# A change to a kernel

A Trainium2 kernel in raw Bass. Each change is traced through the code before it is run; then its result is given, and at the end why.

## The inputs

From the reference program:

~~~python
D_MODEL = 1024
BATCH = 1
SEQ = 256
DEPTH = 1
GRID_W = 64
CTX_LEN = 256
RMS_EPS = 1e-6
SHORT_CONV = 3
D_HYENA = 512
HYENA_ORDER = 2
HYENA_EMB_BANDS = 16
HYENA_EMB_DIM = 1 + 2 * HYENA_EMB_BANDS
HYENA_FILTER_HIDDEN = 64
HYENA_DECAY_TARGET = 1e-2
HYENA_MIN_DECAY = math.log(HYENA_DECAY_TARGET) / 1.5
HYENA_MAX_DECAY = math.log(HYENA_DECAY_TARGET) / 0.3
MLSTM_HEADS = 4
MLSTM_HEAD_DIM = 128
D_MLSTM = MLSTM_HEADS * MLSTM_HEAD_DIM
MLSTM_CHUNK = 128
N_BRANCHES = 2
HY_COLS = (HYENA_ORDER + 1) * D_HYENA
ML_COLS = 4 * D_MLSTM
GATE_COLS = 4 * MLSTM_HEADS
MERGE_COLS = N_BRANCHES * D_MODEL
ML_START = HY_COLS
GATE_START = ML_START + ML_COLS
MERGE_START = GATE_START + GATE_COLS
D_IN_PROJ = MERGE_START + MERGE_COLS
N_EXPERTS = 16
EC_CAPACITY_FACTOR = 2
D_FF_EXPERT = 2 * D_MODEL
DEPTH_2 = 2
HEAD_DIM = 64
ATTN_GROUPS = ((128, 1), (512, 4), (2048, 16))
N_GROUPS = len(ATTN_GROUPS)
HEADS_PER_GROUP = 6
N_ATTN_HEADS = N_GROUPS * HEADS_PER_GROUP
def setup_inputs(seed=0):
    out = dict(first_inputs(seed))
    for name, value in second_inputs(seed + 1).items():
        if name != "x":
            out[name + "_2"] = value
    return out
def setup_inputs(seed=0):
    import zlib
    import numpy as np
    out = dict(_drawn_inputs(seed))
    spreads = {}
    factors = {'b_ada': 3.164,
     'norm_mix_g': 8.0,
     'norm_ffn_g': 38.953,
     'hy_f_b1': 8.0,
     'hy_f_w2': 2.803,
     'hy_f_b2': 7.081,
     'hy_f_w3': 2.897,
     'ml_norm_g': 64.0,
     'rel_bias_2': 8.0,
     'b_in_2': 8.0,
     'ctx': 8.0,
     'c_ctx': 8.0,
     'b_in': 4.856,
     'ml_conv': 8.0,
     'w_branch_ml': 2.889,
     'final_norm_g': 2.704}
    for name, (base, spread) in spreads.items():
        noise = np.random.default_rng([zlib.crc32(name.encode()), seed]).standard_normal(out[name].shape)
        drawn = base * np.exp(spread * noise) if base else spread * noise
        out[name] = __import__('jax').numpy.asarray(drawn.astype(out[name].dtype))
    for name, factor in factors.items():
        out[name] = (out[name] * factor).astype(out[name].dtype)
    return out
~~~

## The kernel

This version passes the check below. Parts that the changes do not touch are left out, as marked.

~~~python
from contextlib import ExitStack
import numpy as np
import concourse.bass as bass
from concourse import mybir
F32 = mybir.dt.float32
F32R = mybir.dt.float32r
ACT = mybir.ActivationFunctionType
ALU = mybir.AluOpType
AX = mybir.AxisListType
P = 128
T = 256
D = 1024
KD = D // P
DEPTH_2 = 2
RING = 4
XRING = 6
SLOT = 4096
# ... lines 18 to 30 left out
QK_A, V_A, QK_R, V_R, G_R, GATE_2 = 0, 2304, 3456, 5504, 7552, 9600
RH = 4
# ... lines 33 to 37 left out
C_ADA, C_NMIX, C_NFFN, C_BIN, C_BMERGE = 0, 48, 56, 64, 92
D_HYC, D_MLC, D_MLG, D_C, D_CC, D_HSKIP = 0, 36, 60, 64, 72, 80
E_QKA, E_QKR, E_GG = 0, 18, 34
QKR_AT = (3, 3, 2, 0, 0, 0)
VR_AT = (0, 0, 0, 2, 1, 1)
AHEAD = 2
class Units:
    def __init__(self):
        self.first, self.engine, self.count, self.per = {}, [], [], {"A": 0, "V": 0}
    def add(self, name, n, engines="V"):
        self.first[name] = len(self.engine)
        for i in range(n):
            e = engines[i % len(engines)]
            self.per[e] += 1
            self.engine.append(e)
            self.count.append(self.per[e])
    def freed_before(self, u, v):
        for w in range(u + 1, v):
            if self.engine[w] == self.engine[u]:
                self.count[w] -= 1
        self.count[u] = self.count[v] - 1
    def at(self, name, i=0):
        return self.first[name] + i
def norm_units(units, name, turned, early):
# ... lines 62 to 66 left out
    if turned:
        units.add(f"{turned}.1", 2, "V")
def layer_units(units, l):
    if l == 0:
# ... lines 71 to 83 stand in the diff
    units.add(f"attn{l}.{HPG - 1}", 1, "V")
    units.add(f"yaT{l}", 2, "V")
    units.add(f"rs{l}.0", 1, "V")
    for h in range(RH):
# ... lines 88 to 107 stand in the diff
    u.add("packs", 2)
    u.add("sin1", 1)
# ... lines 110 to 161 left out
def kernel_program(nc, a, k, out):
    U = plan_units()
    with ExitStack() as ctx:
        def sb(name, cols, rows=P):
            return ctx.enter_context(nc.sbuf_tensor(name + "_sb", [rows, cols], F32))
        def sem(name):
            return ctx.enter_context(nc.semaphore(name))
        bank = [ctx.enter_context(nc.psum_tensor(f"bank{i}", [P, 512], F32)) for i in range(8)]
        arena_r = {}
        with ExitStack() as places:
            def part_tensor(name, cols):
                return places.enter_context(nc.sbuf_tensor(name + "_parts", [P, cols], F32R))
            ring_r, hT_r, at = part_tensor("ring", RING * SLOT), part_tensor("hT", KD * T), 0
# ... lines 175 to 186 left out
        colC = sb("colC", 2 * P)
        sm = sb("sm", 640)
        rel_table = nc.dram_tensor("rel_table", (AH, P, 384), F32, kind="Internal").ap()
        def region(off, *dims):
            n = int(np.prod(dims))
            v = arena[:, off:off + n]
            if len(dims) == 2:
                return v.rearrange("p (a b) -> p a b", a=dims[0])
            if len(dims) == 3:
                return v.rearrange("p (a b c) -> p a b c", a=dims[0], b=dims[1])
            if len(dims) == 4:
                return v.rearrange("p (a b c d) -> p a b c d", a=dims[0], b=dims[1], c=dims[2])
            return v
        def parts(off, k):
            base = max(o for o in arena_r if o <= off)
            return arena_r[base][:, off - base:off - base + k * T].rearrange("p (k t) -> p k t", k=k)
# ... lines 203 to 265 left out
        qka = region(0, 18, T)
        va = region(4608, 2, AH * AD)
        relB = region(6912, AH, T)
        qkr = region(11520, 16, T)
# ... lines 270 to 277 left out
        yr = region(0, 2, 2048)
        merged2 = region(8704, 8, T)
        ln1 = region(11520, 2, D)
        ln2 = region(13568, 2, D)
        gates2 = region(15616, 16, T)
# ... lines 283 to 291 stand in the diff
        distmask = arena[0:AH, 21536:21920]
        onehot = arena[0:32, 21920:22304]
# ... lines 294 to 341 left out
        names = """x_landed packs_landed tables_landed filt_landed small_landed cst_set x_norm ctx_norm filt_sum sin_arg1
            sin_arg2 sin1_ready sin2_ready silu_c cols_ready conv_done qk_ready vaug_ones lf_ready
            m_ready softplus_arg softplus_l w_row_arg w_row inter_arg inter_rows w_arg w_exp hm_ready
            y_spec merged_ready bc_diag dve_step act_step var_ready sqrt_ready unit_done freed_act
# ... lines 346 to 353 stand in the diff
        half_landed = [sem(f"half{i}_landed") for i in range(RING)]
        def w_cols(w, c0, width):
# ... lines 356 to 373 left out
        for c0, last in ((0, U.at("hy0", 1)), (512, U.at("hy1", 1)), (1024, U.at("hy2", 1)),
                         (ML0 + 1536, U.at("o", 1)),
                         (MERGE0, U.at("mergeA", 1)), (MERGE0 + 512, U.at("mergeA", 3)),
                         (MERGE0 + 1024, U.at("merge0", 1)), (MERGE0 + 1536, U.at("merge1", 1))):
# ... lines 378 to 397 left out
        halves, half_at, n_part = [], {}, 0
        def add_half(key, src, unit, part=False):
            nonlocal n_part
            half_at.setdefault(key, len(halves))
            n_part += part
            halves.append((src, tuple(src.shape[1:]), unit, n_part if part else None))
# ... lines 404 to 410 left out
        def columns(w, c0, width):
            return w.rearrange("(k p) c -> p k c", p=P)[:, :, c0:c0 + width]
        for l in range(DEPTH_2):
            w2 = a["w_in_2"][l]
# ... lines 415 to 444 stand in the diff
        def halves_by(name, i=0):
            return sum(h[2] <= U.at(name, i) for h in halves)
# ... lines 447 to 456 left out
        def wait_emptied(eng, name, n=None):
            last = {}
            i0 = U.first[name]
            total = n
            if total is None:
                later = [f for f in U.first.values() if f > i0]
                total = (min(later) if later else len(U.engine)) - i0
            for u in range(i0, i0 + total):
                last[U.engine[u]] = U.count[u]
            for e, v in last.items():
                eng.wait_ge(freed[e], v)
        block = ctx.enter_context(nc.Block())
        @block.sync
        def _(sp):
            def load(n, parts):
                for (off, size), src in parts:
                    o = (n % RING) * SLOT + off
                    dst = ring[:, o:o + size]
                    if len(src.shape) == 3:
                        dst = dst.rearrange("p (k c) -> p k c", k=src.shape[1])
                    sp.dma_start(dst, src).then_inc(landed[n % RING], 16)
            for dst, src in first_loads:
                sp.dma_start(dst, src).then_inc(s["packs_landed"], 16)
            for dst, src in filter_loads:
                sp.dma_start(dst, src).then_inc(s["filt_landed"], 16)
            for dst, src in window_loads:
                sp.dma_start(dst, src).then_inc(s["x_landed"], 16)
# ... lines 484 to 570 left out
                g.tensor_tensor(low, half(n)[0], high.bitcast(F32), ALU.subtract).then_inc(s["lo_ready"], 1)
        @block.scalar
        def _(act):
            A = nc.scalar
            chain = [0]
            def link(ins):
                chain[0] += 1
                ins.then_inc(s["act_step"], 1)
                act.wait_ge(s["act_step"], chain[0])
            def take(name, i=0):
                u = U.at(name, i)
                assert U.engine[u] == "A", name
                act.wait_ge(s["unit_done"], u + 1)
                return bank[u % 8]
            def give(ins):
                ins.then_inc(s["freed_act"], 1)
# ... lines 587 to 655 left out
            for d in range(2):
                ins = A.activation(rw(5)[:, d * T:(d + 1) * T], rw(1)[:, d * T:(d + 1) * T], ACT.Exp,
                                   bias=rsm[:, 2 + d:3 + d])
# ... lines 659 to 662 left out
            for d in range(2):
                A.activation(rw(0)[:, d * T:(d + 1) * T], rw(4)[:, d * T:(d + 1) * T], ACT.Exp, scale=-1.0,
                             bias=rsm[:, 4 + d:5 + d])
# ... lines 666 to 689 left out
            def merge_gates(name, n, g0):
                for i in range(n):
                    b = take(name, i)
                    for j in range(2):
                        m = g0 + 2 * i + j
                        ins = A.activation(gates[:, m], b[:, j * T:(j + 1) * T], ACT.Sigmoid,
                                           bias=colA[:, C_BMERGE + m:C_BMERGE + m + 1])
# ... lines 697 to 712 left out
            act.wait_ge(s["soft_arg"], 1)
            A.activation(affn.rearrange("p t e -> p (t e)"), affn.rearrange("p t e -> p (t e)"), ACT.Exp).then_inc(s["aff_exp"], 1)
            give(A.copy(bc5[:, 0:512], take("bc5", 0)[:]))
            def expert(e):
                act.wait_ge(s["slots_used"], e * PER_EXPERT + 4)
                A.activation(sact, bank[0][:], ACT.Silu).then_inc(s["a_read"], 1)
                act.wait_ge(s["slots_used"], e * PER_EXPERT + 12)
                A.copy(ysb, bank[0][:, 0:T]).then_inc(s["y_evac"], 1)
# ... lines 721 to 724 left out
            def high_parts(count):
                for n in range(high_made[0], min(count, len(halves))):
                    act.wait_ge(half_landed[n % RING], 16 * (n // RING + 1))
                    A.copy(half(n, ring_r)[1], half(n)[0]).then_inc(s["hi_ready"], 1)
# ... lines 729 to 737 stand in the diff
            def high_x(name, t):
# ... lines 739 to 745 stand in the diff
                act.wait_ge(s["var_ready"], nroot[0])
                A.activation(sm[:, 8 + t:9 + t], sm[:, 25 + 2 * t:26 + 2 * t], ACT.Sqrt,
                             bias=cst[:, 2:3]).then_inc(s["sqrt_ready"], 1)
# ... lines 749 to 754 left out
            for l in range(DEPTH_2):
                if l == 0:
# ... lines 757 to 768 stand in the diff
                        A.activation(sc[:, 0:3], sc[:, 0:3], ACT.Exp, bias=sm[:, 58:59], accum_out=sm[:, 60:61])
                        A.activation(sc[:, 3:9], sc[:, 3:9], ACT.Exp, bias=sm[:, 59:60],
# ... lines 771 to 784 stand in the diff
                for h in range(RH):
# ... lines 786 to 818 stand in the diff
        def _(dve):
            V = nc.vector
            chain = [0]
            def link(ins):
                chain[0] += 1
                ins.then_inc(s["dve_step"], 1)
                dve.wait_ge(s["dve_step"], chain[0])
            def take(name, i=0):
                u = U.at(name, i)
                assert U.engine[u] == "V", name
                dve.wait_ge(s["unit_done"], u + 1)
                return bank[u % 8]
            def give(ins):
                ins.then_inc(s["freed_dve"], 1)
            def tt(o, i0, i1, op=ALU.mult):
                return V.tensor_tensor(o, i0, i1, op)
            def stt(o, i0, sc, i1, op0, op1):
                return V.scalar_tensor_tensor(o, i0, sc, i1, op0, op1)
            def inv_root(k, var, rt, inv):
                dve.wait_ge(s["sqrt_ready"], k)
                link(V.reciprocal(inv, rt))
            b = take("packs", 0)
            V.tensor_copy(colB[:, 0:80], b[:, P:P + 80])
            V.tensor_copy(colA[:, 0:108], b[:, 0:108]).then_inc(s["freed_dve"], 1)
# ... lines 843 to 860 left out
            dve.sem_inc(s["freed_dve"], 1)
# ... lines 862 to 864 left out
            dve.sem_inc(s["freed_dve"], 1)
# ... lines 866 to 901 left out
            dve.sem_inc(s["var_ready"], 1)
# ... lines 903 to 924 left out
            dve.sem_inc(s["freed_dve"], 1)
# ... lines 926 to 981 left out
            dve.sem_inc(s["freed_dve"], 1)
            ada_columns(1)
            dve.sem_inc(s["freed_dve"], 1)
# ... lines 985 to 1010 left out
            dve.sem_inc(s["freed_dve"], 1)
# ... lines 1012 to 1014 left out
            dve.sem_inc(s["freed_dve"], 1)
# ... lines 1016 to 1030 left out
            dve.sem_inc(s["freed_dve"], 1)
# ... lines 1032 to 1046 left out
                dve.sem_inc(s["freed_dve"], 1)
# ... lines 1048 to 1075 left out
            dve.sem_inc(s["var_ready"], 1)
# ... lines 1077 to 1144 left out
                dve.sem_inc(s["var_ready"], 1)
# ... lines 1146 to 1158 left out
            dve.sem_inc(s["soft_arg"], 1)
            dve.sem_inc(s["freed_dve"], 1)
# ... lines 1161 to 1245 left out
            rms(4)
            for t in range(2):
# ... lines 1248 to 1258 stand in the diff
                    c, t = order[i]
                    b = held[c, t] = take(name, i) if i < 3 else take(f"{name}.last")
                    link(stt(b[:], x3[:, t, 512 * c:512 * c + 512], ALPHA, b[:], ALU.mult, ALU.add))
                    return V.bn_stats(bn[:, t, c], b[:])
                def normed(t, ins):
# ... lines 1264 to 1266 left out
                    dve.sem_inc(s["var_ready"], 1)
# ... lines 1268 to 1275 left out
                    for c in range(2):
# ... lines 1277 to 1281 left out
                        dve.sem_inc(s["freed_dve"], 1)
# ... lines 1283 to 1295 left out
                return v[:, 2 * i:2 * i + 2].rearrange("p k t -> p (k t)")
            def low_x(name, t, n0):
# ... lines 1298 to 1312 stand in the diff
                        low_x(f"xT{l}", t, 2 * t)
                dve.wait_ge(s["vb_landed"], 16 * (l + 1))
                for i in range(3):
                    wd = 512 if i < 2 else 128
# ... lines 1317 to 1322 stand in the diff
                        ins = V.tensor_scalar(ya[:, t, j * AD:(j + 1) * AD], b[:, t * AD:(t + 1) * AD], sm[:, 62 + t:63 + t], None, ALU.mult)
                    give(ins)
                relg = relB.rearrange("p (g j) t -> p g j t", g=NG)
                for j in range(HPG):
                    b0, b1, b2 = (take(f"score{l}.{j}", i) for i in range(3))
                    if j:
                        dve.wait_ge(s["unit_done"], U.at(f"pT{l}.{j - 1}", 2) + 1)
                    else:
                        dve.wait_ge(s["freed_dve"], U.count[U.at(f"va{l}", 5)])
# ... lines 1332 to 1337 left out
                    dve.wait_ge(s["freed_dve"], U.count[U.at(f"score{l}.{j}", 2)])
# ... lines 1339 to 1341 left out
                    dve.sem_inc(s["sc_ready"], 1)
                    if j:
                        attention_out(j - 1)
                    if j == 0:
                        dve.wait_ge(s["vr_landed"], 48 + 16 * l)
# ... lines 1347 to 1354 stand in the diff
                            tt(rm1, b2, cos2)
# ... lines 1356 to 1361 stand in the diff
                        give(tt(v, take(f"vr{l}.{j}", i)[:], v, ALU.add))
                    dve.wait_ge(s["exp_done"], HPG * l + j + 1)
                    if j:
                        dve.wait_ge(s["freed_dve"], U.count[U.at(f"attn{l}.{j - 1}")])
# ... lines 1366 to 1372 left out
                for h in range(RH):
                    b = take(f"rs{l}.{h}")
                    if h >= 2:
                        dve.wait_ge(s["unit_done"], U.at(f"ro{l}.{h - 2}", 1) + 1)
                    give(tt(pr[:, h % 2], b[:, 0:384], decay[:, h]))
                for h in range(RH):
                    for t in range(2):
                        dve.wait_ge(s["freed_act"], U.count[U.at(f"ro{l}.{h}", t)])
                        c = 2 * (2 * h + t)
                        link(V.bn_stats(bn[:, 0, 0], yr[:, t, h * 512:(h + 1) * 512]))
# ... lines 1383 to 1410 stand in the diff
                           s["x_done"], 8 * l + 4, f"x2T{l}", 8 * l + 4)
                for t in range(2):
# ... lines 1413 to 1423 stand in the diff
                           f"xT{l + 1}" if inner else None, 8 * (l + 1))
        @block.tensor
        def _(pe):
            M = nc.tensor
            def open_unit(name, i=0):
                u = U.at(name, i)
                if u >= 8:
                    v = u - 8
                    pe.wait_ge(freed[U.engine[v]], U.count[v])
                return bank[u % 8]
            def close(ins):
                ins.then_inc(s["unit_done"], 1)
            def mm(o, l, r, first=True, last=True):
                return M.matmul(o, l, r, start=first, stop=last)
# ... lines 1438 to 1693 left out
            def expert(e, last=False):
                pe.wait_ge(s["xg_copied"], e + 1)
                for c in range(8):
# ... lines 1697 to 1699 left out
                    for q in range(2):
                        kt_ = 2 * (c % 4) + q
# ... lines 1702 to 1739 left out
            def weights(n):
                pe.wait_ge(s["lo_ready"], n + 1)
                low, high = half(n, ring_r)
                return high, low
            def mm3(o, lhs, rhs, first, last):
                mm(o, lhs[0], rhs[0], first, False)
                mm(o, lhs[0], rhs[1], False, False)
# ... lines 1747 to 1752 stand in the diff
                    ins = mm3(o, both(w, slice(None), q, slice(c, c + P)), both(xT, slice(None), q), q == 0, q == nk - 1)
                return ins
            def unit_T(name, i, n, xT, nk=KD, c0=0):
                b = open_unit(name, i)
                for j in range(2):
                    ins = cols_T(b[:, j * T:(j + 1) * T], n, c0 + j * P, xT, nk)
                close(ins)
            def turn_x(name, t, count):
                for i in range(2):
                    pe.wait_ge(s["x_done"], count + 2 * t + i + 1)
# ... lines 1763 to 1767 left out
            def first_chunk_N(name, n, turned, count):
                for t in range(2):
                    b = open_unit(name, t)
                    for q in range(KD):
                        if t == 0 and q == 5:
                            turn_x(turned, 1, count)
# ... lines 1774 to 1781 stand in the diff
            def chunk_N(name, i0, n, width, xT, made=None):
                banks = [open_unit(name, i0 + t) for t in range(2)]
                steps = 2 if width == 512 else 1
                nk = KD // steps
# ... lines 1786 to 1796 stand in the diff
                    if h < steps - 1:
                        ins.then_inc(s["slots_used"], 1)
            for l in range(DEPTH_2):
                if l == 0:
                    turn_x(f"xT{l}", 0, 0)
                first_chunk_N(f"va{l}", half_at["va", l], f"xT{l}", 8 * l)
# ... lines 1803 to 1809 stand in the diff
                    if j == 0:
# ... lines 1811 to 1819 left out
                for j in range(HPG):
# ... lines 1821 to 1835 left out
                    close(mm(b[:, 0:T], q_, k_))
# ... lines 1837 to 1843 stand in the diff
                    for i in range(3):
# ... lines 1845 to 1856 left out
                wait_emptied(pe, f"qkr{l}.2")
# ... lines 1858 to 1866 left out
                for h in range(RH):
# ... lines 1868 to 1872 left out
                    b = open_unit(f"ro{l}.{h}", 1)
# ... lines 1874 to 1882 stand in the diff
                        for t in range(2):
                            ins = tr(b[:, q * T + t * P:q * T + (t + 1) * P], yr[:, t, (2 * c + q) * P:(2 * c + q + 1) * P])
                    close(ins)
                wait_emptied(pe, f"yaT{l}")
# ... lines 1887 to 1899 stand in the diff
                    b = open_unit(f"mixo{l}", 2) if t == 0 else open_unit(f"mixo{l}.last")
                    for q in range(KD):
# ... lines 1902 to 1907 left out
                        if t == 1 and q == 3:
                            ins.then_inc(s["slots_used"], 1)
                    close(ins)
# ... lines 1911 to 1917 stand in the diff
                            b = open_unit(f"hnT{l}", c)
                            for q in range(2):
# ... lines 1920 to 1926 stand in the diff
                    for q in range(2):
                        kt_ = 2 * i + q
# ... lines 1929 to 1932 left out
                    elif (t, c) == (1, 1):
                        ins.then_inc(s["slots_used"], 1)
                late = NF // 2 - 2
                for i in range(NF // 2):
                    if i < 2:
                        wait_emptied(pe, f"hnT{l}", i + 1)
                    else:
                        wait_emptied(pe, f"ffu{l}.{i}")
# ... lines 1941 to 1948 left out
def constants():
# ... lines 1950 to 1959 left out
    tt = np.linspace(0.0, 1.0, T, dtype=f)[:, None]
# ... lines 1961 to 1963 left out
    lo, hi = np.log(1e-2) / 1.5, np.log(1e-2) / 0.3
# ... lines 1965 to 2035 left out
~~~

## The check

Each version is built for the chip and then run in the instruction-level simulator with its race detector on. The run must end, and the outputs must be finite and agree with the reference within bounds. A version can fail by a data race, a semaphore race, a deadlock, NaN or inf, wrong values, a read of memory that it has not written, or a refusal by the build. The simulator fills memory that was never written with NaN and refuses most reads of bytes that still belong to an earlier tile. The race detector takes semaphore waits and drains, with what follows from them, as order. Queue order serves between TensorE's matmuls and transposes, except in the row-tile case below; on another engine it does not order a compute instruction's write after an earlier compute instruction's read, whatever the distance. It also counts as data races, when nothing orders them, two engines on one PSUM bank and 32-partition quadrant, reads included; two matmuls from different row tiles of one tiling mode into one bank and quadrant; and two Pool instructions in which different Q7 cores both read or both write the same 16 partitions, the cores being counted from each operand's start partition. A wait on an engine's compute instruction covers its earlier compute instructions. Most reads of SBUF or PSUM bytes last written under another tensor's name are refused, padding included.

## Change 1, to the kernel above

~~~diff
--- before.py
+++ after.py
@@ -71,13 +71,13 @@
         units.add(f"xT{l}.0", 2, "V")
         units.add(f"xT{l}.1", 2, "V")
     units.add(f"va{l}", 6, "V")
-    units.add(f"qka{l}", 9, "A")
+    units.add(f"qka{l}", 18, "V")
     for j in range(HPG):
         units.add(f"score{l}.{j}", 3, "V")
         if j:
             units.add(f"attn{l}.{j - 1}", 1, "V")
         if QKR_AT[j]:
-            units.add(f"qkr{l}.{j}", QKR_AT[j], "V")
+            units.add(f"qkr{l}.{j}", 2 * QKR_AT[j], "V")
         if VR_AT[j]:
             units.add(f"vr{l}.{j}", 2 * VR_AT[j], "V")
         units.add(f"pT{l}.{j}", 3, "A")
@@ -88,20 +88,20 @@
         if h < RH - 1:
             units.add(f"rs{l}.{h + 1}", 1, "V")
         units.add(f"ro{l}.{h}", 2, "A")
-    units.add(f"gate{l}", 8, "A")
+    units.add(f"gate{l}", 16, "AV")
     for c in range(8):
-        units.add(f"gr{l}.{c}", 1, "A")
+        units.add(f"gr{l}.{c}", 2, "AV")
         units.add(f"yrT{l}.{c}", 1, "V")
     units.add(f"mixA{l}", 4, "V")
-    units.add(f"mixB{l}", 4, "V")
+    units.add(f"mixB{l}", 8, "V")
     norm_units(units, f"mixo{l}", f"x2T{l}", 1)
     units.add(f"ffgn{l}", 2, "A")
     units.add(f"ffun{l}", 2, "V")
     for c in range(2, NF // 2):
-        units.add(f"ffg{l}.{c}", 1, "A")
+        units.add(f"ffg{l}.{c}", 2, "AV")
         if c == 2:
             units.add(f"hnT{l}", 2, "V")
-        units.add(f"ffu{l}.{c}", 1, "V")
+        units.add(f"ffu{l}.{c}", 2, "V")
     norm_units(units, f"down{l}", f"xT{l + 1}" if l < DEPTH_2 - 1 else None, 2)
 def plan_units():
     u = Units()
@@ -283,9 +283,12 @@
         pr = region(19712, 2, 384)
         gtmp = region(20864, 2, 512)
         hn = region(19712, 2, 512)
-        hTp = (hT_r[:].rearrange("p (k t) -> p k t", k=KD), parts(26752, KD))
+        spare = region(28800, 3, T)
+        hTp = tuple(v.rearrange("p k t -> p (k t)").rearrange("p (k s t) -> p k s t", k=KD // 2, s=2)
+                    for v in (hT_r[:].rearrange("p (k t) -> p k t", k=KD), parts(26752, KD)))
         yaTp = (parts(23936, 3), parts(10752, 3))
-        ybTp = (parts(4608, 16), parts(11520, 16))
+        ybTp = tuple(v.rearrange("p k t -> p (k t)").rearrange("p (k s t) -> p k s t", k=8, s=2)
+                     for v in (parts(4608, 16), parts(11520, 16)))
         mergedp = (parts(0, 8), parts(8704, 8))
         hFp = (parts(0, NF), parts(NF * T, NF))
         relbuf = arena[0:AH, 28712:29096]
@@ -346,8 +349,8 @@
             freed_dve rel_saved rel_ready moe_landed xn2_ready x1_ready aff_ready rank_ready sel_ready
             row_masked row_spread gathered slots_used xg_copied xg_scaled sg_copied hact a_read hT_evac
             sgT_evac y_evac scat_done acc_done lay_landed vr_landed ln1_landed ln2_landed hi_ready
-            lo_ready x_hi out_saved y_ready exp_done x_done rot_biased yr_ready sc_ready
-            soft_arg sg_turned hT_turned aff_exp vb_landed""".split()
+            lo_ready x_hi out_saved y_ready exp_done x_done yr_ready sc_ready
+            soft_arg sg_turned hT_turned aff_exp vb_landed spared folded""".split()
         s = {n: sem(n) for n in names}
         landed = [sem(f"slot{i}_landed") for i in range(RING)]
         expert_landed = [sem(f"expert{i}_landed") for i in range(XRING)]
@@ -415,30 +418,30 @@
             for i in range(3):
                 add_chunks(("va", l), w2, V_A + 512 * i, 512 if i < 2 else 128, U.at(f"va{l}", 2 * i + 1))
             for i in range(9):
-                add_half(("qka", l), columns(w2, QK_A + 256 * i, 256), U.at(f"qka{l}", i))
+                add_half(("qka", l), columns(w2, QK_A + 256 * i, 256), U.at(f"qka{l}", 2 * i + 1))
             nq = nv = 0
             for j in range(HPG):
                 for i in range(QKR_AT[j]):
-                    add_half(("qkr", l, j), columns(w2, QK_R + 256 * nq, 256), U.at(f"qkr{l}.{j}", i))
+                    add_half(("qkr", l, j), columns(w2, QK_R + 256 * nq, 256), U.at(f"qkr{l}.{j}", 2 * i + 1))
                     nq += 1
                 for i in range(VR_AT[j]):
                     add_chunks(("vr", l, j), w2, V_R + 512 * nv, 512, U.at(f"vr{l}.{j}", 2 * i + 1))
                     nv += 1
             for i in range(8):
-                add_half(("gate", l), columns(w2, GATE_2 + 256 * i, 256), U.at(f"gate{l}", i))
+                add_half(("gate", l), columns(w2, GATE_2 + 256 * i, 256), U.at(f"gate{l}", 2 * i + 1))
             for i in range(8):
-                add_half(("gr", l), columns(w2, G_R + 256 * i, 256), U.at(f"gr{l}.{i}"))
+                add_half(("gr", l), columns(w2, G_R + 256 * i, 256), U.at(f"gr{l}.{i}", 1))
             for i in range(2):
                 add_half(("mixA", l), columns(a["w_attn_proj_2"][l], 512 * i, 512), U.at(f"mixA{l}", 2 * i + 1))
             for i in range(8):
-                add_half(("mixB", l), columns(a["w_ret_proj_2"][l], P * i, P), U.at(f"mixB{l}", i // 2), i % 2 == 0)
+                add_half(("mixB", l), columns(a["w_ret_proj_2"][l], P * i, P), U.at(f"mixB{l}", i))
             for i in range(2):
                 add_chunks(("mixo", l), a["w_out_2"][l], 512 * i, 512, U.at(f"mixo{l}", 1) if i == 0 else U.at(f"mixo{l}.last"))
             add_chunks(("ffn", l), a["w_ffn_gate_2"][l], 0, 512, U.at(f"ffgn{l}", 1))
             add_chunks(("ffn", l), a["w_ffn_up_2"][l], 0, 512, U.at(f"ffun{l}", 1))
             for i in range(2, NF // 2):
-                add_half(("ff", l), columns(a["w_ffn_gate_2"][l], 256 * i, 256), U.at(f"ffg{l}.{i}"))
-                add_half(("ff", l), columns(a["w_ffn_up_2"][l], 256 * i, 256), U.at(f"ffu{l}.{i}"))
+                add_half(("ff", l), columns(a["w_ffn_gate_2"][l], 256 * i, 256), U.at(f"ffg{l}.{i}", 1))
+                add_half(("ff", l), columns(a["w_ffn_up_2"][l], 256 * i, 256), U.at(f"ffu{l}.{i}", 1))
             for i in range(NF // 2):
                 src = a["w_ffn_down_2"][l][2 * P * i:2 * P * (i + 1)].rearrange("(k p) c -> p k c", p=P)
                 add_half(("down", l), src, U.at(f"down{l}.last"), i < NF // 2 - 1)
@@ -729,9 +732,26 @@
                 high_made[0] = max(high_made[0], count)
             root(4, sm[:, 8:10], sm[:, 4:6])
             nroot = [4]
+            folds = [0]
             def take2(name, i=0):
                 high_parts(halves_by(name, i) + AHEAD)
                 return take(name, i)
+            def set_aside(name, i, c=None):
+                high_parts(halves_by(name, 2 * i + 1) + AHEAD)
+                for j in range(2):
+                    u, n = U.at(name, 2 * i + j), folds[0]
+                    folds[0] += 1
+                    act.wait_ge(s["unit_done"], u + 1)
+                    if n >= 3:
+                        act.wait_ge(s["folded"], n - 2)
+                    A.activation(spare[:, n % 3], bank[u % 8][:, T:2 * T], ACT.Identity,
+                                 bias=0.0 if c is None else colC[:, c + j:c + j + 1]).then_inc(s["spared"], 1)
+            def take_folded(name, i=0, c=None):
+                set_aside(name, i, c)
+                u = U.at(name, 2 * i)
+                assert U.engine[u] == "A", name
+                act.wait_ge(s["folded"], folds[0])
+                return bank[u % 8]
             def next_root(n):
                 nroot[0] += 1
                 root(nroot[0], sm[:, 8:8 + n], sm[:, 0:n])
@@ -739,7 +759,7 @@
                 for i in range(2):
                     u = U.at(f"{name}.{t}", i)
                     act.wait_ge(s["unit_done"], u + 1)
-                    A.copy(hTp[0][:, 4 * i:4 * i + 4, t * P:(t + 1) * P],
+                    A.copy(hTp[i][:, :, 0, t * P:(t + 1) * P],
                            bank[u % 8][:].rearrange("p (k t) -> p k t", k=4)).then_inc(s["x_hi"], 1)
             def norm_root(t):
                 nroot[0] += 1
@@ -757,12 +777,7 @@
                     for t in range(2):
                         high_x(f"xT{l}", t)
                 for i in range(9):
-                    b = take2(f"qka{l}", i)
-                    for j in range(2):
-                        m = 2 * i + j
-                        c = l * P + E_QKA + m
-                        ins = A.activation(qka[:, m], b[:, j * T:(j + 1) * T], ACT.Identity, bias=colC[:, c:c + 1])
-                    give(ins)
+                    set_aside(f"qka{l}", i, l * P + E_QKA + 2 * i)
                 for j in range(HPG):
                     def softmax_exp():
                         act.wait_ge(s["sc_ready"], HPG * l + j + 1)
@@ -771,14 +786,7 @@
                                      accum_out=sm[:, 61:62]).then_inc(s["exp_done"], 1)
                     softmax_exp()
                     for i in range(QKR_AT[j]):
-                        high_parts(halves_by(f"qkr{l}.{j}", i) + AHEAD)
-                        u = U.at(f"qkr{l}.{j}", i)
-                        act.wait_ge(s["unit_done"], u + 1)
-                        for q in range(2):
-                            c = l * P + E_QKR + 2 * (sum(QKR_AT[:j]) + i) + q
-                            v = bank[u % 8][:, q * T:(q + 1) * T]
-                            ins = A.activation(v, v, ACT.Identity, bias=colC[:, c:c + 1])
-                        ins.then_inc(s["rot_biased"], 1)
+                        set_aside(f"qkr{l}.{j}", i, l * P + E_QKR + 2 * (sum(QKR_AT[:j]) + i))
                     for i in range(3):
                         b = take2(f"pT{l}.{j}", i)
                         give(A.copy(pT[:, 3 * i:3 * i + 3].rearrange("p k t -> p (k t)"), b[:, 0:384]))
@@ -786,33 +794,31 @@
                     for t in range(2):
                         give(A.copy(yr[:, t, h * 512:(h + 1) * 512], take(f"ro{l}.{h}", t)[:]))
                 for i in range(8):
-                    b = take2(f"gate{l}", i)
-                    for q in range(2):
-                        c = l * P + E_GG + 16 + 2 * i + q
-                        ins = A.activation(gates2[:, 2 * i + q], b[:, q * T:(q + 1) * T], ACT.Sigmoid, bias=colC[:, c:c + 1])
-                    give(ins)
-                    if i == 3:
+                    b = take_folded(f"gate{l}", i, l * P + E_GG + 16 + 2 * i)
+                    give(A.activation(gates2[:, 2 * i:2 * i + 2].rearrange("p q t -> p (q t)"), b[:], ACT.Sigmoid))
+                    if i == 0:
                         next_root(8)
                 for i in range(8):
-                    b = take2(f"gr{l}.{i}")
+                    b = take_folded(f"gr{l}.{i}", 0, l * P + E_GG + 2 * i)
                     if i >= 2:
                         act.wait_ge(s["freed_dve"], U.count[U.at(f"yrT{l}.{i - 2}")])
-                    for q in range(2):
-                        c = l * P + E_GG + 2 * i + q
-                        ins = A.activation(gtmp[:, i % 2, q * T:(q + 1) * T], b[:, q * T:(q + 1) * T], ACT.Silu, bias=colC[:, c:c + 1])
-                    give(ins)
+                    give(A.activation(gtmp[:, i % 2], b[:], ACT.Silu))
+                high_parts(halves_by(f"mixA{l}", 3) + AHEAD)
+                for i in range(4):
+                    set_aside(f"mixB{l}", i)
                 high_parts(halves_by(f"mixo{l}.last") + AHEAD)
                 norm_parts(f"x2T{l}")
                 for t in range(2):
                     b = take2(f"ffgn{l}", t)
                     give(A.activation(gtmp[:, t], b[:], ACT.Silu))
                 for i in range(2, NF // 2):
-                    b = take2(f"ffg{l}.{i}")
+                    b = take_folded(f"ffg{l}.{i}")
                     if i < 4:
                         act.wait_ge(s["freed_dve"], U.count[U.at(f"ffun{l}", i - 2)])
                     else:
                         act.wait_ge(s["freed_dve"], U.count[U.at(f"ffu{l}.{i - 2}")])
                     give(A.activation(gtmp[:, i % 2], b[:], ACT.Silu))
+                    set_aside(f"ffu{l}.{i}", 0)
                 high_parts(halves_by(f"down{l}.last") + AHEAD)
                 norm_parts(f"xT{l + 1}" if l < DEPTH_2 - 1 else None)
         @block.vector
@@ -1248,11 +1254,7 @@
                 for h in range(2):
                     v = x3[:, t, 512 * h:512 * h + 512]
                     stt(v, v, sm[:, 12 + t:13 + t], fnorm[:, 512 * h:512 * h + 512], ALU.mult, ALU.mult).then_inc(s["x_done"], 1)
-            nroot = [4]
-            def next_root(n):
-                nroot[0] += 1
-                dve.sem_inc(s["var_ready"], 1)
-                inv_root(nroot[0], sm[:, 0:n], sm[:, 8:8 + n], sm[:, 16:16 + n])
+            nroot, folds = [4], [0]
             def layer_norm(name, order, w, landed_sem, landed_count, signal, signalled, turned=None, n0=0):
                 held = {}
                 def summed(i):
@@ -1298,15 +1300,21 @@
                 for i in range(2):
                     b = take(f"{name}.{t}", i)[:].rearrange("p (k t) -> p k t", k=4)
                     dve.wait_ge(s["x_hi"], n0 + i + 1)
-                    hi, lo = (v[:, 4 * i:4 * i + 4, t * P:(t + 1) * P] for v in hTp)
+                    hi, lo = (hTp[i][:, :, s_, t * P:(t + 1) * P] for s_ in range(2))
                     give(tt(lo, b, hi.bitcast(F32), ALU.subtract))
             def split(pair, i, b):
                 link(V.tensor_copy(flat(pair[0], i), b[:]))
                 give(tt(flat(pair[1], i), b[:], flat(pair[0], i).bitcast(F32), ALU.subtract))
-            def split_product(pair, i, name, other):
-                b = take(name)
-                link(tt(b[:], b[:], other))
-                split(pair, i, b)
+            def fold(name, i, outs=None):
+                b = bank[U.at(name, 2 * i) % 8]
+                for j in range(2):
+                    n, v = folds[0], bank[U.at(name, 2 * i + j) % 8]
+                    folds[0] += 1
+                    dve.wait_ge(s["spared"], n + 1)
+                    dst = outs[:, j] if outs is not None else b[:, j * T:(j + 1) * T]
+                    tt(dst, v[:, 0:T], spare[:, n % 3], ALU.add).then_inc(s["folded"], 1)
+                dve.wait_ge(s["folded"], folds[0])
+                return b
             for l in range(DEPTH_2):
                 if l == 0:
                     for t in range(2):
@@ -1317,6 +1325,9 @@
                     for t in range(2):
                         b = take(f"va{l}", 2 * i + t)
                         give(tt(va[:, t, 512 * i:512 * i + wd], b[:, 0:wd], vbias_a[:, 512 * i:512 * i + wd], ALU.add))
+                for i in range(9):
+                    fold(f"qka{l}", i, qka[:, 2 * i:2 * i + 2])
+                    dve.sem_inc(s["freed_dve"], 2)
                 def attention_out(j):
                     b = take(f"attn{l}.{j}")
                     for t in range(2):
@@ -1347,8 +1358,7 @@
                     if QKR_AT[j]:
                         for i in range(QKR_AT[j]):
                             hh = sum(QKR_AT[:j]) + i
-                            b2 = take(f"qkr{l}.{j}", i)[:].rearrange("p (q t) -> p q t", q=2)
-                            dve.wait_ge(s["rot_biased"], RH * 2 * l + hh + 1)
+                            b2 = fold(f"qkr{l}.{j}", i)[:].rearrange("p (q t) -> p q t", q=2)
                             cos2 = rope[:, 0].unsqueeze(1).broadcast_to([P, 2, T])
                             sin2 = rope[:, 1].unsqueeze(1).broadcast_to([P, 2, T])
                             rm1 = rm[:, hh % 2]
@@ -1356,6 +1366,7 @@
                             link(tt(b2, b2, sin2))
                             tt(qkr[:, 2 * hh], rm1[:, 0], b2[:, 1], ALU.subtract)
                             give(tt(qkr[:, 2 * hh + 1], b2[:, 0], rm1[:, 1], ALU.add))
+                            dve.sem_inc(s["freed_dve"], 1)
                     for i in range(2 * VR_AT[j]):
                         n = sum(VR_AT[:j]) + i // 2
                         v = vr[:, i % 2, 512 * n:512 * n + 512]
@@ -1383,28 +1394,42 @@
                         link(V.bn_aggr(sm[:, 24 + c:26 + c], bn[:, 0, 0]))
                 mvr = sm[:, 24:40].rearrange("p (n c) -> p n c", c=2)
                 link(V.tensor_scalar(sm[:, 0:8], mvr[:, :, 1], LN_EPS, None, ALU.add))
-                next_root(8)
-                for h in range(RH):
-                    for t in range(2):
-                        n = 2 * h + t
-                        v = yr[:, t, h * 512:(h + 1) * 512]
-                        link(V.tensor_scalar(v, v, sm[:, 24 + 2 * n:25 + 2 * n], sm[:, 16 + n:17 + n], ALU.subtract, ALU.mult))
-                    dve.sem_inc(s["yr_ready"], 1)
+                dve.sem_inc(s["var_ready"], 1)
+                nroot[0] += 1
+                root8 = nroot[0]
+                for n in range(8):
+                    fold(f"gate{l}", n)
+                    dve.sem_inc(s["freed_dve"], 1)
+                    if n == 0:
+                        inv_root(root8, sm[:, 0:8], sm[:, 8:16], sm[:, 16:24])
+                    h, t = divmod(n, 2)
+                    v = yr[:, t, h * 512:(h + 1) * 512]
+                    link(V.tensor_scalar(v, v, sm[:, 24 + 2 * n:25 + 2 * n], sm[:, 16 + n:17 + n], ALU.subtract, ALU.mult))
+                    if t == 1:
+                        dve.sem_inc(s["yr_ready"], 1)
                 for c in range(8):
+                    fold(f"gr{l}.{c}", 0)
+                    dve.sem_inc(s["freed_dve"], 1)
                     dve.wait_ge(s["freed_act"], U.count[U.at(f"gr{l}.{c}")])
-                    split_product(ybTp, c, f"yrT{l}.{c}", gtmp[:, c % 2])
+                    b = take(f"yrT{l}.{c}")
+                    link(tt(b[:], b[:], gtmp[:, c % 2]))
+                    b3 = b[:].rearrange("p (k t) -> p k t", k=2)
+                    hi, lo = (ybTp[c // 4][:, 2 * (c % 4):2 * (c % 4) + 2, s_] for s_ in range(2))
+                    link(V.tensor_copy(hi, b3))
+                    give(tt(lo, b3, hi.bitcast(F32), ALU.subtract))
                 wait_emptied(dve, f"gate{l}")
                 for i in range(4):
                     give(tt(merged2[:, 2 * i:2 * i + 2].rearrange("p k t -> p (k t)"), take(f"mixA{l}", i)[:],
                             gates2[:, 2 * i:2 * i + 2].rearrange("p k t -> p (k t)")))
                 for i in range(4):
                     m = merged2[:, 2 * i:2 * i + 2].rearrange("p k t -> p (k t)")
-                    b = take(f"mixB{l}", i)
+                    b = fold(f"mixB{l}", i)
                     if i == 0:
                         wait_emptied(dve, f"mixA{l}")
                     link(tt(b[:], b[:], gates2[:, 8 + 2 * i:10 + 2 * i].rearrange("p k t -> p (k t)")))
                     link(tt(b[:], b[:], m, ALU.add))
                     split(mergedp, i, b)
+                    dve.sem_inc(s["freed_dve"], 1)
                 if l == 0:
                     dve.wait_ge(s["x_done"], 4)
                 layer_norm(f"mixo{l}", ((0, 0), (0, 1), (1, 0), (1, 1)), ln1, s["ln1_landed"], 32 * (l + 1),
@@ -1413,11 +1438,17 @@
                     b = take(f"ffun{l}", t)
                     dve.wait_ge(s["freed_act"], U.count[U.at(f"ffgn{l}", t)])
                     give(tt(hn[:, t], b[:], gtmp[:, t]))
-                for i in range(2):
-                    split(hFp, i, take(f"hnT{l}", i))
                 for i in range(2, NF // 2):
+                    fold(f"ffg{l}.{i}", 0)
+                    dve.sem_inc(s["freed_dve"], 1)
+                    if i == 2:
+                        for c in range(2):
+                            split(hFp, c, take(f"hnT{l}", c))
+                    b = fold(f"ffu{l}.{i}", 0)
                     dve.wait_ge(s["freed_act"], U.count[U.at(f"ffg{l}.{i}")])
-                    split_product(hFp, i, f"ffu{l}.{i}", gtmp[:, i % 2])
+                    link(tt(b[:], b[:], gtmp[:, i % 2]))
+                    split(hFp, i, b)
+                    dve.sem_inc(s["freed_dve"], 1)
                 inner = l < DEPTH_2 - 1
                 layer_norm(f"down{l}", ((0, 0), (1, 0), (0, 1), (1, 1)), ln2, s["ln2_landed"], 32 * (l + 1),
                            s["x_done"] if inner else s["y_ready"], 8 * (l + 1) if inner else 0,
@@ -1747,6 +1778,22 @@
                 return mm(o, lhs[1], rhs[0], False, last)
             def both(pair, *at):
                 return tuple(v[at] for v in pair)
+            def tokens(q, t):
+                v = hTp[q // 4][:, q % 4, :, t * P:(t + 1) * P]
+                return v[:, 0], v[:, 1]
+            def wide_T(name, i, n, c, pair, nk):
+                w, b = weights(n), open_unit(name, i)
+                for q in range(nk):
+                    v = pair[2 * q // nk][:, q % (nk // 2)]
+                    if q:
+                        mm(b[:, 0:T], w[1][:, q, c:c + P], v[:, 0], False, False)
+                    ins = mm(b[:], w[0][:, q, c:c + P], v.rearrange("p s t -> p (s t)"), q == 0, q == nk - 1)
+                    if q == 0:
+                        mm(b[:, 0:T], w[1][:, q, c:c + P], v[:, 0], False, False)
+                close(ins)
+            def unit_wide(name, i, n):
+                for j in range(2):
+                    wide_T(name, 2 * i + j, n, j * P, hTp, KD)
             def cols_T(o, n, c, xT, nk):
                 w = weights(n)
                 for q in range(nk):
@@ -1774,8 +1821,7 @@
                         if q % 4 == 0:
                             wait_emptied(pe, f"{turned}.{t}", q // 4 + 1)
                             w = weights(n + q // 4)
-                        ins = mm3(b[:], both(hTp, slice(None), q, slice(t * P, (t + 1) * P)), both(w, slice(None), q % 4),
-                                  q == 0, q == KD - 1)
+                        ins = mm3(b[:], tokens(q, t), both(w, slice(None), q % 4), q == 0, q == KD - 1)
                         if t == 1 and q == 3:
                             ins.then_inc(s["slots_used"], 1)
                     close(ins)
@@ -1786,11 +1832,12 @@
                 for h in range(steps):
                     w = weights(n + h)
                     if made:
-                        wait_emptied(pe, made, 2 * h + 2)
+                        wait_emptied(pe, made, 4 * h + 4)
                     for t in range(2):
                         for q in range(nk):
                             kt_ = h * nk + q
-                            ins = mm3(banks[t][:, 0:width], both(xT, slice(None), kt_, slice(t * P, (t + 1) * P)),
+                            x_ = tokens(kt_, t) if xT is hTp else both(xT, slice(None), kt_, slice(t * P, (t + 1) * P))
+                            ins = mm3(banks[t][:, 0:width], x_,
                                       both(w, slice(None), q, slice(0, width)), kt_ == 0, kt_ == KD - 1)
                         if h == steps - 1:
                             close(ins)
@@ -1803,7 +1850,7 @@
                 for i in range(1, 3):
                     chunk_N(f"va{l}", 2 * i, half_at["va", l] + 2 * i, 512 if i < 2 else 128, hTp)
                 for i in range(9):
-                    unit_T(f"qka{l}", i, half_at["qka", l] + i, hTp)
+                    unit_wide(f"qka{l}", i, half_at["qka", l] + i)
                 wait_emptied(pe, f"qka{l}")
                 def attention(j):
                     wait_emptied(pe, f"pT{l}.{j}")
@@ -1837,7 +1884,7 @@
                     if j:
                         attention(j - 1)
                     for i in range(QKR_AT[j]):
-                        unit_T(f"qkr{l}.{j}", i, half_at["qkr", l, j] + i, hTp)
+                        unit_wide(f"qkr{l}.{j}", i, half_at["qkr", l, j] + i)
                     for i in range(VR_AT[j]):
                         chunk_N(f"vr{l}.{j}", 2 * i, half_at["vr", l, j] + 2 * i, 512, hTp)
                     pe.wait_ge(s["exp_done"], HPG * l + j + 1)
@@ -1874,9 +1921,9 @@
                     mm(b[:], pr[:, h % 2, P:T], vr[:, 0, h * 512:(h + 1) * 512], True, False)
                     close(mm(b[:], pr[:, h % 2, T:T + P], vr[:, 1, h * 512:(h + 1) * 512], False, True))
                 for i in range(8):
-                    unit_T(f"gate{l}", i, half_at["gate", l] + i, hTp)
+                    unit_wide(f"gate{l}", i, half_at["gate", l] + i)
                 for c in range(8):
-                    unit_T(f"gr{l}.{c}", 0, half_at["gr", l] + c, hTp)
+                    unit_wide(f"gr{l}.{c}", 0, half_at["gr", l] + c)
                     pe.wait_ge(s["yr_ready"], RH * l + c // 2 + 1)
                     b = open_unit(f"yrT{l}.{c}")
                     for q in range(2):
@@ -1887,13 +1934,8 @@
                 for i in range(4):
                     unit_T(f"mixA{l}", i, half_at["mixA", l] + i // 2, yaTp, 3, 256 * (i % 2))
                 wait_emptied(pe, f"yrT{l}.7")
-                for i in range(4):
-                    b = open_unit(f"mixB{l}", i)
-                    for j in range(2):
-                        ins = cols_T(b[:, j * T:(j + 1) * T], half_at["mixB", l] + 2 * i + j, 0, ybTp, 16)
-                        if j == 0:
-                            ins.then_inc(s["slots_used"], 1)
-                    close(ins)
+                for i in range(8):
+                    wide_T(f"mixB{l}", i, half_at["mixB", l] + i, 0, ybTp, 16)
                 n = half_at["mixo", l]
                 chunk_N(f"mixo{l}", 0, n, 512, mergedp, f"mixB{l}")
                 for t in range(2):
@@ -1911,7 +1953,7 @@
                 first_chunk_N(f"ffgn{l}", half_at["ffn", l], f"x2T{l}", 8 * l + 4)
                 chunk_N(f"ffun{l}", 0, half_at["ffn", l] + 2, 512, hTp)
                 for i in range(2, NF // 2):
-                    unit_T(f"ffg{l}.{i}", 0, half_at["ff", l] + 2 * (i - 2), hTp)
+                    unit_wide(f"ffg{l}.{i}", 0, half_at["ff", l] + 2 * (i - 2))
                     if i == 2:
                         wait_emptied(pe, f"ffun{l}")
                         for c in range(2):
@@ -1920,7 +1962,7 @@
                                 for t in range(2):
                                     ins = tr(b[:, q * T + t * P:q * T + (t + 1) * P], hn[:, t, (2 * c + q) * P:(2 * c + q + 1) * P])
                             close(ins)
-                    unit_T(f"ffu{l}.{i}", 0, half_at["ff", l] + 2 * (i - 2) + 1, hTp)
+                    unit_wide(f"ffu{l}.{i}", 0, half_at["ff", l] + 2 * (i - 2) + 1)
                 banks = [open_unit(f"down{l}", i) for i in range(3)] + [open_unit(f"down{l}.last")]
                 def down_product(i, t, c):
                     w = weights(half_at["down", l] + i)
~~~

### Trace

1. Hunks in order.
 - Units: qka becomes 18 V units; qkr doubles; gate, gr and ffg become "AV" pairs; mixB 8 V; ffu 2 V.
 - Regions: `spare = region(28800, 3, T)`; hTp and ybTp are re-cut as (k, s, t), with hi at s=0 and lo at s=1.
 - Semaphores: rot_biased goes; spared and folded come.
 - Halves: the unit indices of qka, qkr, gate, gr and ff move to the odd unit of each pair; mixB's become one unit per half, and mixB loses `part`.
 - ACT: set_aside and take_folded, and high_x into hTp[i].
 - DVE: fold, low_x, split_product removed, root interleaved with gate folds.
 - PE: tokens, wide_T, unit_wide, `4 * h + 4`, and mixB through wide_T without slots_used.

2. Layout. hTp[0] holds 4·2·256 = 2048 columns, chunks 0–3; hTp[1] starts at 26752, ends at 28800 and holds chunks 4–7. high_x writes `hTp[i][:, :, 0, ...]` from four 128-column blocks, which is [P,4,128] on both sides. low_x takes s=0 and s=1 of the same view. tokens(5, 1) gives hTp[1] chunk 1, columns 128:256, hi then lo. ybTp has 8·512 = 4096 columns per half; c=5 writes `ybTp[1][:, 2:4, s_]`, chunks 10 and 11. In wide_T with nk=16 and q=10, pair[20//16=1], index 2: the same chunk. With nk=8 and q=7: pair[1], index 3. Indices agree.

3. Does wide_T compute the three products? At q=0 the 512-column matmul starts the bank; then `w[1]` times hi adds to 0:T. Later q add both, and the final wide matmul carries stop. Columns 0:T hold wh·xh + wl·xh and T:2T hold wh·xl. Per the Trainium skill's PSUM page, the first matmul clears the bits of the whole bank and later ones add where the bit is set. All 512 columns were written by that first matmul, so the sums hold. The output is 512 fp32, exactly one bank.

4. spare bytes. 28800 to 29568 begins where hTp[1] ends. relbuf, 28712:29096, overlaps it. Can ACT's first spare write meet relbuf's user? The last lo chunk of hTp[1], 28544:28800, already overlaps relbuf and is written by low_x. PE waits for the xT units to be emptied within va's first two units, qka follows, and ACT writes spare only after qka's unit_done. Any ordering that low_x has with relbuf therefore reaches ACT. The arena's declared end and other users of 29096:29568 are left out.

5. spare rotation. n=0,1,2 write slots 0,1,2. n=3 waits folded ≥ 1, so fold 0 has read slot 0. n=17 waits ≥ 15, fold 14, slot 2. Fold n waits spared ≥ n+1. Each semaphore has one producing engine, in the same n order on both sides: qka, qkr.j, gate, gr, mixB, then ffg.i/ffu.i. No wait can be met by a foreign increment.

6. Bank conflicts in fold. j=0 writes 0:T of bank 2i after ACT finished reading that bank's T:2T; ACT may meanwhile read bank 2i+1, a different bank. j=1 waits for that second read, then writes T:2T of bank 2i. `wait_ge(s["folded"], folds[0])` precedes every later use on DVE. take_folded waits the same total before Sigmoid or Silu reads the pair. No simultaneous bank access is found.

7. Freeing counts. For gate, unit 2i is A, freed by the Sigmoid give; unit 2i+1 is V, freed by sem_inc after fold's wait. qka frees two after fold. gr gives V, then yrT V; DVE runs fold, sem_inc, yrT give. ff order is ffun, ffg V, hnT two, ffu two, and DVE does the same. Totals match the unit counts.

8. In qkr, mixB and ffu, `give(tt(...))` is followed at once by `dve.sem_inc(s["freed_dve"], 1)`. Could that increment stand in for the give, letting PE reopen bank 2i while the tt reads it? The skill warns that a sequencer-only increment may fire before an engine instruction completes. The pair's second count needs both increments, so mergedp, hFp and qkr consumers are covered: mixo waits mixB units 0–3, then 0–7. Only reopening the first bank rests on count[u] alone. The check says a wait on an engine's compute instruction covers its earlier compute instructions. Whether sem_inc counts as such is not printed, so a doubt stays, without a demonstrated failure.

9. Progress at the root: DVE raises var_ready, folds gate 0, then waits for sqrt. ACT sets gate 0 aside, waits folded, does Sigmoid, then next_root. No cycle. yr_ready rises after n=1,3,5,7 and PE needs it at c//2+1, after all gates have issued. For gr c, ACT's Silu waits for yrT c−2 only. For ffg 2, ACT waits for ffun 0, which DVE freed before folding.

10. Ring progress: set_aside(i) requests through the pair's half plus AHEAD=2. With four slots, half m needs m−4 consumed, which is earlier than the current half. mixB drops four `part` marks per layer and PE drops four slots_used increments, so later part numbers still agree. mixB 2 and 3 land after mixA's last unit; nothing in mixA needs them.

11. Biases go once, into the lo half, at c+j: gate c = l·P+E_GG+16+2i, gr E_GG+2i, as before. A bias of 0.0 on Identity is the float form that bias-less Exp calls leave at default. ACT and DVE may both touch PSUM with fp32.

12. Removed waits. rot_biased goes with its only reader; folded and spared replace it. qka's writes move to DVE; spared follows unit_done, hence PE's earlier reads of 0:4608. PE's wait_emptied on qka now looks at freed_dve. SP waits that might name mixB or qka indices stand in left-out lines.

13. Forecast: layout, sums, counts and progress hold. The riskiest access is the first spare write beside the old users and the reopening in step 8; the first is closed by unit_done after the emptied xT units, the second leans on the detector's rule. A pass is expected, with a data race as the leading alternative.

Verdict before the run: it passes the check (chance of passing: 70 in 100).

### Result

The version failed with a semaphore race.

~~~text
SemaphoreRace: PE (I-7560) waits for semaphore $138 freed_dve >= 125, which can be met by DVE (I-3675) (incremented it to 125) and also by DVE (I-3675) (incremented it to 125), DVE (I-3676) (incremented it to 126), DVE (I-3687) (incremented it to 128): on hardware the wait may pass after either.
~~~

## Trying a fix

Step 8 found it. I-3675 is likely a qkr give(tt(...)), raising freed_dve to 125, and I-3676 the bare sem_inc after it, which may come first and let PE reopen bank 2i. The same pair ends mixB and ffu. The increment must follow completion.

~~~diff
--- before.py
+++ after.py
@@ -1303,7 +1303,12 @@
                     hi, lo = (hTp[i][:, :, s_, t * P:(t + 1) * P] for s_ in range(2))
                     give(tt(lo, b, hi.bitcast(F32), ALU.subtract))
-            def split(pair, i, b):
+            def split(pair, i, b, paired=False):
                 link(V.tensor_copy(flat(pair[0], i), b[:]))
-                give(tt(flat(pair[1], i), b[:], flat(pair[0], i).bitcast(F32), ALU.subtract))
+                ins = tt(flat(pair[1], i), b[:], flat(pair[0], i).bitcast(F32), ALU.subtract)
+                if paired:
+                    link(ins)
+                    dve.sem_inc(s["freed_dve"], 2)
+                else:
+                    give(ins)
             def fold(name, i, outs=None):
                 b = bank[U.at(name, 2 * i) % 8]
@@ -1366,6 +1371,6 @@
                             link(tt(b2, b2, sin2))
                             tt(qkr[:, 2 * hh], rm1[:, 0], b2[:, 1], ALU.subtract)
-                            give(tt(qkr[:, 2 * hh + 1], b2[:, 0], rm1[:, 1], ALU.add))
-                            dve.sem_inc(s["freed_dve"], 1)
+                            link(tt(qkr[:, 2 * hh + 1], b2[:, 0], rm1[:, 1], ALU.add))
+                            dve.sem_inc(s["freed_dve"], 2)
                     for i in range(2 * VR_AT[j]):
                         n = sum(VR_AT[:j]) + i // 2
@@ -1429,6 +1434,5 @@
                     link(tt(b[:], b[:], gates2[:, 8 + 2 * i:10 + 2 * i].rearrange("p k t -> p (k t)")))
                     link(tt(b[:], b[:], m, ALU.add))
-                    split(mergedp, i, b)
-                    dve.sem_inc(s["freed_dve"], 1)
+                    split(mergedp, i, b, True)
                 if l == 0:
                     dve.wait_ge(s["x_done"], 4)
@@ -1448,6 +1452,5 @@
                     dve.wait_ge(s["freed_act"], U.count[U.at(f"ffg{l}.{i}")])
                     link(tt(b[:], b[:], gtmp[:, i % 2]))
-                    split(hFp, i, b)
-                    dve.sem_inc(s["freed_dve"], 1)
+                    split(hFp, i, b, True)
                 inner = l < DEPTH_2 - 1
                 layer_norm(f"down{l}", ((0, 0), (1, 0), (0, 1), (1, 1)), ln2, s["ln2_landed"], 32 * (l + 1),
~~~

link waits on dve_step, so the last reader of both banks has completed before one sem_inc adds 2, the form qka already uses. Totals stay two per pair, and hnT keeps its single give. The other new sem_inc calls follow fold's wait on folded, which covers earlier gives. The added waits are met by DVE's own instructions, so no cycle arises. The remaining risk is a fault hidden further on, such as spare against old arena users. Chance of passing: 77 in 100.

The patched version passed the check.

The run confirms that ordering the pair's increments after the give's completion removes the reported race; it tests neither the ids' match to qkr nor any hunk alone, and the patched version was not run on a chip. The patch cures the fault at all three printed tails. It still holds bank 2i+1 until the tail ends, though that bank is read out after `fold`.

## Why change 1 failed

The deciding rule is on the Trainium skill's PSUM page: the sequencer waits only for earlier engine instructions to be dispatched, so its own increment does not signal their completion. Before the change each qkr, mixB and ffu unit was freed by one increment, carried by the engine instruction that read the bank last, and no `sem_inc` followed it in those loops. On a chip PE could write bank 2i while DVE reads it: a collision or wrong data (not run).

The trace in hindsight. Step 8 reached the place and cited the rule, then set it aside as "Whether sem_inc counts as such is not printed". The cited page does settle it: it classes semaphore operations as sequencer instructions. The check's sentence about an engine's earlier instructions was stretched to cover one.

`pe.wait_ge(freed[U.engine[v]], U.count[v])`, with the pair's counts running n, n+1, shows that either increment can supply n. That is a semaphore race, which step 13 did not name; it offered a data race as the alternative.

Step 7 named what frees the gate, qka and gr units, but for qkr, mixB and ffu it compared only totals and order, not which instruction carries each count. The patched version keeps those totals and changes only how the counts are raised.

Step 9's "only" is loose: ACT's Silu also waits on `folded`. Step 8's "Only reopening the first bank" is false: ACT's wait for `U.count[U.at(f"ffu{l}.{i - 2}")]`, before it rewrites `gtmp`, rests on the same lower count. Step 10 is off for mixB 2: by its own m−4 rule that half needs only mixA's first half, done at unit 1; mixB 3 is the one that needs mixA's last unit.

To carry over. When a change adds a sequencer increment to a semaphore that engine instructions also raise, look for a wait that takes a give's count. If there is one, a completion wait or an explicit drain must stand between that give and the sequencer increment that follows it; otherwise the waiter can be released by that increment. A wait for a count that needs both increments is not released early by their order.
